# A change to a kernel

A Trainium2 kernel in raw Bass. Each change is traced through the code before it is run; then its result is given, and at the end why.

## The inputs

From the reference program:

~~~python
D_MODEL = 1024
BATCH = 1
SEQ = 256
DEPTH = 1
N_HEADS = 8
QK_NOPE_DIM = 64
QK_ROPE_DIM = 32
V_HEAD_DIM = 64
Q_LORA_RANK = 256
KV_LORA_RANK = 128
ATTN_WIDTH = N_HEADS * V_HEAD_DIM
CONV_WIDTH = 512
CONV_K = 3
N_BRANCH = 2
BRANCH_WIDTH = 512
D_FF = 2816
N_SUB = 3
ROPE_THETA = 10000.0
Q_BLOCK = 128
EPS = 1e-6
IN_COLS = Q_LORA_RANK + KV_LORA_RANK + QK_ROPE_DIM + 3 * CONV_WIDTH + N_BRANCH * D_MODEL
GRID_W = 64
HEAD_DIM_A = 128
N_Q_HEADS_A = 8
N_KV_HEADS_A = 2
HEAD_DIM_B = 64
N_HEADS_PER_DIL = 4
DIL_PAIRS = ((128, 1), (512, 4), (2048, 16))
N_HEADS_B = N_HEADS_PER_DIL * len(DIL_PAIRS)
BAND_BLOCK = 64
N_REL_BUCKETS = 32
REL_MAX_DIST = 1024
D_FF_2 = 4 * D_MODEL
D_PLE = 256
NORM_EPS = 1e-6
NEG_INF = -1e30
SPLIT_SIZES = (
    N_Q_HEADS_A * HEAD_DIM_A,
    N_KV_HEADS_A * HEAD_DIM_A,
    N_KV_HEADS_A * HEAD_DIM_A,
    N_HEADS_B * HEAD_DIM_B,
    N_HEADS_B * HEAD_DIM_B,
    N_HEADS_B * HEAD_DIM_B,
    D_MODEL,
    D_MODEL,
)
def setup_inputs(seed=0):
    out = dict(first_inputs(seed))
    for name, value in second_inputs(seed + 1).items():
        if name != "x":
            out[name + "_2"] = value
    return out
def setup_inputs(seed=0):
    import zlib
    import numpy as np
    out = dict(_drawn_inputs(seed))
    spreads = {}
    factors = {'b_ada': 2.871,
     'q_a_norm': 8.0,
     'kv_a_norm': 8.0,
     'q_norm_nope': 8.0,
     'k_norm_nope': 8.0,
     'q_norm_rope': 8.0,
     'k_norm_rope': 8.0,
     'norm_mix_g_2': 7.644,
     'b_gate_2': 21.684,
     'q_norm_g_2': 8.0,
     'k_norm_g_2': 8.0,
     'norm_ple_g_2': 200.0,
     'norm_mlp_g_2': 5.835,
     'p_2': 3.428,
     'w_ple_gate_2': 4.888,
     'w_ple_2': 3.437}
    for name, (base, spread) in spreads.items():
        noise = np.random.default_rng([zlib.crc32(name.encode()), seed]).standard_normal(out[name].shape)
        drawn = base * np.exp(spread * noise) if base else spread * noise
        out[name] = __import__('jax').numpy.asarray(drawn.astype(out[name].dtype))
    for name, factor in factors.items():
        out[name] = (out[name] * factor).astype(out[name].dtype)
    return out
~~~

## The kernel

This version passes the check below. Parts that the changes do not touch are left out, as marked.

~~~python
from contextlib import ExitStack
import numpy as np
import concourse.bass as bass
from concourse import mybir
from concourse.alu_op_type import AluOpType as ALU
F32, F32R, I32, BF16 = mybir.dt.float32, mybir.dt.float32r, mybir.dt.int32, mybir.dt.bfloat16
FN = mybir.ActivationFunctionType
AXIS = mybir.AxisListType
NR, NS = 4, 4
U = 2048
D, T, NF, NH1 = 1024, 256, 8, 22
EPS = 1e-6
# ... lines 13 to 19 stand in the diff
def down_order(n):
    k, late = range(n - LATE), range(n - LATE, n)
    return [(0, k), (1, k), (0, late), (1, late)] + [(f, range(n)) for f in range(2, 8)]
def unit_list():
# ... lines 24 to 29 left out
    def ada(*ids):
        return ("ada", [("ada", i, 0, 1024) for i in ids])
    def ada_pairs(first, n):
        return [ada(first + i, first + i + 1) for i in range(0, n, 2)]
    def mix(ws, adas, places):
        out = []
        assert len(adas) == len(places)
        for i, w in enumerate(ws):
            out += [a for a, p in zip(adas, places) if p == i]
            out.append(w)
# ... lines 40 to 42 left out
    def nat(m, ranges):
        w = sum(b - a for a, b in ranges)
        ks = U // w
# ... lines 46 to 52 stand in the diff
    ws = [("w", [tile("win", k, f) for k in range(8) for f in range(2)]),
          ("w", [t for k in range(8) for t in (tile("win", k, 2), ("win", k, 384, 416))])]
# ... lines 55 to 85 left out
ADA_1 = [1, 3, 4, 5, 8, 10, 11, 13, 13, 15, 17, 17, 19, 19, 21, 23]
ADA_2 = [0, 4, 4, 4, 13, 14, 15, 19]
# ... lines 88 to 95 stand in the diff
COLS = [("b_ada", 72), ("norm_w", 24), ("q_a", 2), ("kv_a", 1), ("wq", 1), ("wk", 1), ("conv", 12), ("b_gate", 16),
        ("mix_g", 8), ("mlp_g", 8), ("ple_g", 8)]
ROWS = [("q_rope", 32), ("k_rope", 32), ("q_g", 128), ("k_g", 128), ("fin_g", 1024)]
CONS = [("ident", 128), ("ones", 128), ("invn", 4), ("invh", 48), ("invf", 16)]
# ... lines 100 to 103 left out
    out, at = {}, 0
# ... lines 105 to 119 left out
class Issued:
    def __init__(self, ins):
        self.ins = ins
    def then_inc(self, signal, n):
        if self.ins is not None:
            self.ins.then_inc(signal.sem, n)
class Engine:
    def __init__(self, e):
        self.e, self.passed = e, {}
    def wait_ge(self, signal, value):
        if self.passed.get(signal.name, 0) < value:
            self.passed[signal.name] = value
            if self.e is not None:
                self.e.wait_ge(signal.sem, value)
    def activation(self, o, i, func=FN.Copy, **kw):
        return Issued(self.e and self.e.activation(o, i, func, **kw))
    def tensor_tensor(self, *a):
        return Issued(self.e and self.e.tensor_tensor(*a))
    def tensor_scalar(self, *a, **kw):
        return Issued(self.e and self.e.tensor_scalar(*a, **kw))
    def scalar_tensor_tensor(self, *a):
        return Issued(self.e and self.e.scalar_tensor_tensor(*a))
    def tensor_tensor_reduce(self, *a):
        return Issued(self.e and self.e.tensor_tensor_reduce(*a))
    def tensor_reduce(self, *a):
# ... lines 145 to 150 stand in the diff
        return Issued(self.e and self.e.matmul(o, w, m, start=start, stop=stop, skip_group_check=True))
    def transpose(self, o, i, ident):
        return Issued(self.e and self.e.transpose(o, i, ident))
    def dma_start(self, o, i):
        return Issued(self.e and self.e.dma_start(o, i))
class Turn:
    def __init__(self, ap, before):
        self.ap, self.before = ap, before
# ... lines 159 to 172 left out
        for _ in self.bufs:
# ... lines 174 to 178 left out
class Memory:
# ... lines 180 to 194 left out
        self.csil = sb("csil", [128, 1024])[:, :]
        self.junk = sb("junk", [128, 1024], BF16)[:, :]
        self.con = sb("con", [128, NCON])
        self.cols = sb("cols", [128, NC_])
        self.rows = sb("rows", [128, 64])
        self.mod = sb("mod", [128, 72])
        self.acol = sb("acol", [128, 24])
# ... lines 202 to 204 left out
        self.rbc = sb("rbc", [128, T])[:, :]
        self.st_v, self.st_z, self.st_a = (sb(n, [128, 48])[:, :] for n in ("st_v", "st_z", "st_a"))
        self.nst = sb("nst", [128, 3, 2])
        self.fst = sb("fst", [128, 2, 8])
# ... lines 209 to 222 left out
        self.banks = [Buf(ctx.enter_context(nc.psum_tensor(f"bank{i}", [128, 512], F32))[:, :]) for i in range(8)]
# ... lines 224 to 237 left out
    def cc(self, name, i=0, n=1):
        a = OC[name][0] + i
        return self.cols[:, a:a + n]
    def reg(self, kb, n, dt=None):
        assert kb * 256 + n <= RK * 256
        key = (kb, n, dt)
        if key not in self.regs:
            name = f"R{kb}_{n}" + ("" if dt is None else "r")
            self.regs[key] = self.nc.alloc_sbuf_tensor_at(name, [128, n], dt or F32, offset=self.R0 + kb * 1024)
        return self.regs[key][:, :]
# ... lines 248 to 254 left out
    def hk2(self, k):
        return self.h[:, 0, k, :], self.h[:, 1, k, :]
# ... lines 257 to 262 stand in the diff
        return self.reg(36 + 3 * t, 768).rearrange("p (h d) -> p h d", h=8)
    def qrs(self):
# ... lines 265 to 295 left out
    def xn(self, t):
        return self.reg(38 + 4 * t, 1024)
# ... lines 298 to 307 left out
class Program:
# ... lines 309 to 311 left out
    def up(self, name, *events, by=1):
        s = self.m.sema(name)
        s.n += by
        for ev in events:
            self.m.events[ev] = (name, s.n)
        self.own = s, s.n
        return s, by
    def at(self, *event):
        if event not in self.m.events:
            assert self.e.e is None, event
            return self.m.sema("early"), 0
        name, n = self.m.events[event]
        return self.m.sema(name), n
    def last(self):
        return self.own
    def turn(self, *turns):
        for t in turns:
            for event in t.before:
                self.e.wait_ge(*self.at(*event))
class Plan:
    def __init__(self, m):
        self.m, self.steps = m, []
# ... lines 334 to 344 left out
    def add(self, name, *args):
        self.steps.append((name, args))
# ... lines 347 to 363 left out
        for _ in range(0 if self.hold else n):
# ... lines 365 to 397 left out
        before = self.tiles
# ... lines 399 to 420 left out
    def square(self, st, f, permuted=False):
# ... lines 422 to 431 left out
    def token_factor(self, st, on_pool=False):
        bank = self.m.banks[7].take()
        self.add("token_sums", st, bank, self.last_square)
        if self.last_square:
            done(self.last_square, ("sums", st))
        self.add("token_factor", st, bank, on_pool)
# ... lines 438 to 443 stand in the diff
            self.add("diagonal", st, i, g, on_pool)
            diag.append(g)
        return st, bank, diag
    def norm_rows(self, norm, func=FN.Copy):
        st, bank, diag = norm
        for i, g in enumerate(diag):
            self.add("spread", st, i, bank, g)
            done(g, ("spread", st, i))
        self.add("rbc", st, bank, func)
        done(bank, ("rbc", st))
    def hx(self, st, f, permuted=False):
# ... lines 455 to 468 left out
    def glu2(self, st, bk, j, between=None):
        banks = [bk.take(), bk.take()]
# ... lines 471 to 493 left out
        banks = {}
# ... lines 495 to 501 left out
    def residual(self, st, f, bank, nst, permuted=False, shift=None):
# ... lines 503 to 505 left out
        self.hx(nst, f, permuted)
        self.square(nst, f, permuted)
        self.hold = False
        if f == 5 and shift:
            self.add("shift_hi", shift)
            self.add("shift_lo", shift)
# ... lines 512 to 521 stand in the diff
        for _ in range(NR):
            self.load()
        self.add("load_rows")
        for f in range(NF):
            self.add("square_0", f)
            if f:
                self.add("sum_squares_0", f)
        for i in range(2):
            self.add("csil", i, cb[i])
            done(cb[i], ("csil", i))
        self.last_square = None
        norm = self.x_norm("f1")
        self.take_unit()
# ... lines 535 to 547 stand in the diff
            if k:
                self.fill()
# ... lines 550 to 553 left out
            for j in range(8):
                for i in range(2):
                    self.mm(128, "up", "f1", j, k, i, bk[j])
# ... lines 557 to 1054 left out
    def ple(self):
# ... lines 1056 to 1091 left out
        self.add("final_square", 2)
        self.add("final_scaled", 2)
        for k in range(8):
# ... lines 1095 to 1105 stand in the diff
        for half in range(2):
            self.add("last_final", half)
# ... lines 1108 to 1126 left out
class Sync(Program):
    def run(self):
        steps = {"load_c": self.load_c, "load_con": self.load_con, "load": self.load,
# ... lines 1130 to 1138 left out
    def load_con(self):
        m, e = self.m, self.e
        e.dma_start(m.con[:, :], m.cons_in[:, :]).then_inc(*self.up("con_in", ("con",), by=16))
        e.dma_start(m.cols[:, :], m.cols_in[:, :]).then_inc(*self.up("cols_in", ("cols",), by=16))
    def load(self, i):
        m, e = self.m, self.e
        if i >= NR:
            kind, blocks = m.units[i - NR]
            if kind == "ada":
                e.wait_ge(*self.at("ada", blocks[-1][1]))
# ... lines 1149 to 1158 left out
    def load_mask(self):
        m, e = self.m, self.e
        e.wait_ge(*self.at("x", "f1", 7))
# ... lines 1162 to 1211 left out
    def end(self):
        e = self.e
        for i in range(3):
            e.wait_ge(*self.at("out", i))
# ... lines 1216 to 1222 stand in the diff
                 "pv_1": self.pv_1, "branch": self.branch, "bias_table": self.bias_table, "natural": self.natural,
                 "turn_2": self.turn_2, "scores_A": self.scores_a, "turn_pA": self.turn_pa, "pv_A": self.pv_a,
# ... lines 1225 to 1229 left out
        for name, args in self.plan.steps:
            if name in steps:
# ... lines 1232 to 1261 left out
    def spread_c(self, i, bank):
        m, e = self.m, self.e
        e.wait_ge(*self.at("silu_c"))
# ... lines 1265 to 1270 stand in the diff
        b = bank.ap
        e.wait_ge(*self.at("acc", st, NF - 2 if sq else NF - 1))
        if not sq:
# ... lines 1274 to 1276 left out
            ins.then_inc(*self.up("token_sums", ("sums", st)))
# ... lines 1278 to 1284 left out
    def spread(self, st, i, bank, g):
        m, e = self.m, self.e
        e.wait_ge(*self.at("diagonal", st, i))
        e.matmul(bank.ap[:, 128 * i:128 * (i + 1)], m.ones, g.ap[:, 0:128], i == 0, True).then_inc(
            *self.up("factors_spread", ("spread", st, i)))
    def up_tile(self, st, j, k, i, bank):
# ... lines 1291 to 1574 left out
    def last_gate(self, n, k, bank):
        m, e = self.m, self.e
        t, a, b, _ = PLE_PARTS[n]
# ... lines 1578 to 1599 left out
def gain_of(m, st, f):
    if st in ("m1", "f2"):
        i = 8 * SUB[st] + f
        return m.acol[:, i:i + 1]
    return m.cc({"m2": "mix_g", "ml": "mlp_g", "pl": "ple_g"}[st], f)
def hx_tiles(m, st, f, permuted):
    src, (hi, lo) = m.x[:, f, :], m.hk(f)
    return (perm(src), classes(hi), classes(lo)) if permuted else (src, hi, lo)
# ... lines 1608 to 1614 stand in the diff
                 "conv_shift": self.conv_shift, "conv_tap": self.conv_tap, "conv_xs": self.conv_xs, "conv_gate_shift": self.conv_gate_shift,
                 "conv_hi": self.conv_hi, "gate_shift": self.gate_shift, "gate_tanh": self.gate_tanh,
# ... lines 1617 to 1630 left out
    def hi(self, i, w, parts):
# ... lines 1632 to 1639 left out
    def load_x(self):
# ... lines 1641 to 1643 left out
    def silu_c(self):
# ... lines 1645 to 1647 left out
        e.activation(c, c, FN.Silu).then_inc(*self.up("c_silu", ("silu_c",)))
    def csil(self, i, bank):
        m, e = self.m, self.e
        e.wait_ge(*self.at("spread_c", i))
        e.activation(m.csil[:, 512 * i:512 * i + 512], bank.ap).then_inc(*self.up("c_silu", ("csil", i)))
    def square_0(self, f):
        m, e = self.m, self.e
        e.wait_ge(*self.at("x_in", f // 4))
        e.activation(m.reg(36 + f, 256), m.x[:, f, :], FN.Square).then_inc(*self.up("squares", ("square", "f1", f)))
    def square(self, st, f, b, permuted):
# ... lines 1658 to 1666 left out
        e.activation(o, x, FN.Square).then_inc(
            *self.up("squares", ("square", st, f), *([] if f else [("acc", st, 0)])))
    def rbc(self, st, bank, func):
# ... lines 1670 to 1675 stand in the diff
        e.wait_ge(*self.at("ada", k))
        e.activation(m.hk(k)[0], m.reg(44 + k, 256), FN.Identity, bias=m.mod[:, k:k + 1]).then_inc(
            *self.up("h_hi", ("h_hi", k)))
    def hx_hi(self, st, f, permuted):
        m, e = self.m, self.e
        src, hi, _ = hx_tiles(m, st, f, permuted)
        e.wait_ge(*self.at("x", X_OF[st], f))
        if st in ("m1", "f2"):
            e.wait_ge(*self.at("acol", SUB[st]))
        e.activation(hi, src, scale=gain_of(m, st, f)).then_inc(*self.up("h_hi", ("hx_hi", st, f)))
    def shift_hi(self, sub):
        m, e = self.m, self.e
        e.wait_ge(*self.at("ada", 24 * sub + 7))
        shift = m.mod[:, 24 * sub:24 * sub + 8].unsqueeze(2).to_broadcast([128, 8, 2])
        e.activation(m.h[:, 0, :, T:T + 2], shift).then_inc(*self.up("shift_hi", ("shift_hi", sub)))
    def silu(self, st, j, bank, s):
# ... lines 1692 to 1694 left out
        e.activation(s.ap, bank.ap[:, 0:T], FN.Silu).then_inc(*self.up("silu", ("silu", st, j)))
# ... lines 1696 to 1699 left out
    def rope_sin(self, b):
        e = self.e
        e.wait_ge(*self.at("rope_angles"))
        e.activation(b.ap[:, 96:128], b.ap[:, 64:96], FN.Sin).then_inc(*self.up("sines"))
        e.activation(b.ap[:, 128:160], b.ap[:, 64:96], FN.Sin, scale=0.5).then_inc(*self.up("sines", ("rope_sin",)))
# ... lines 1705 to 1710 left out
    def c_square(self, i, q, zb, sq):
# ... lines 1712 to 1715 left out
        e.activation(sq.ap[:, T * (i % 2):T * (i % 2) + T], q.ap, FN.Square, bias=zb.ap[:, 0:1]).then_inc(
# ... lines 1717 to 1737 left out
    def conv_xs(self, i, xs, zx):
        e = self.e
        e.wait_ge(*self.at("conv_shift", i, 0))
        e.activation(xs.ap, xs.ap, FN.Identity, bias=zx.ap[:, 0:1]).then_inc(*self.up("conv_xs", ("conv_xs", i)))
    def conv_tap(self, i, y):
        e = self.e
        e.wait_ge(*self.at("conv_u", i))
        e.wait_ge(*self.at("cols"))
        e.activation(y.ap[:, 0:T], y.ap[:, T:2 * T], scale=self.m.cc("conv", 8 + i)).then_inc(
# ... lines 1747 to 1756 left out
    def exp_ready(self):
        m, e = self.m, self.e
        e.wait_ge(*self.at("con"))
        e.activation(m.smx[0:1, 0, 7:8], m.ones[0:1, 0:1], FN.Exp).then_inc(*self.up("scalar_own"))
    def gate_shift(self, f, i, bank, zb):
# ... lines 1762 to 1764 left out
        e.activation(zb.ap[:, 0:1], bank.ap[:, T:T + 1], scale=0.5).then_inc(*self.up("shift_out", ("gate_shift", f, i)))
    def gate_tanh(self, f, i, q, zb):
# ... lines 1767 to 1770 left out
        e.activation(m.gates1(f)[:, T * i:T * i + T], q.ap, FN.Tanh, scale=0.5, bias=zb.ap[:, 0:1]).then_inc(
# ... lines 1772 to 1780 left out
    def v_out(self, t, v_b):
# ... lines 1782 to 1784 left out
        e.activation(m.v1(t), v_b.ap, scale=m.nf[:, 0, 2 + t:3 + t]).then_inc(*self.up("qkv_out", ("v_out", t)))
# ... lines 1786 to 1789 left out
    def head_squares(self, n, t, b, on_act):
        e = self.e
        if on_act:
# ... lines 1793 to 1795 left out
            e.activation(by_head(b.ap[:, 0:8 * w]), src, FN.Square).then_inc(
# ... lines 1797 to 1838 left out
        e.activation(s.ap, s.ap, FN.Silu, bias=zb.ap[:, 0:1]).then_inc(*self.up("silu", ("gate_silu", st, j)))
# ... lines 1840 to 1868 left out
    def exp_a(self, h, s, p):
# ... lines 1870 to 1872 left out
        for t in range(2):
            e.activation(p.ap[:, 256 * t:256 * t + 256], s.ap[:, 256 * t:256 * t + 256], FN.Exp, scale=-1.0,
                         bias=m[:, t:t + 1], accum_out=m[:, 2 + t:3 + t]).then_inc(
# ... lines 1876 to 1889 left out
        at = 0
        for kind, _, n in B_PARTS[what]:
# ... lines 1892 to 1905 left out
        e.activation(p.ap, s.ap, FN.Exp, scale=-1.0, bias=m[:, 2:3], accum_out=m[:, 4:5]).then_inc(
            *self.up("exp", ("exp_B", n)))
# ... lines 1908 to 1918 left out
    def gate2_tanh(self, f, q):
# ... lines 1920 to 1922 left out
        e.activation(q.ap, q.ap, FN.Tanh, scale=0.5, bias=m.bhalf[:, f:f + 1]).then_inc(
# ... lines 1924 to 1949 left out
    def x_square(self, t, h, b):
# ... lines 1951 to 1954 left out
        e.activation(m.junk[:, 512 * t:512 * t + 512], b.ap, FN.Square, accum_out=m.fst[:, t, h:h + 1]).then_inc(
            *self.up("squares", ("x_square", t, h)))
    def x_out(self, t, h, b):
        m, e = self.m, self.e
        e.activation(m.xn(t)[:, 512 * h:512 * h + 512], b.ap).then_inc(*self.up("x_out", ("x_out", t, h)))
    def ple_tanh(self, n, bank, q):
        m, e = self.m, self.e
        t, a, b, _ = PLE_PARTS[n]
# ... lines 1963 to 1965 left out
        e.activation(q.ap[:, 0:b - a], bank.ap[:, a % 512:a % 512 + b - a], FN.Tanh, scale=m.fst[:, t, 6:7]).then_inc(
            *self.up("gate_tanh", ("ple_tanh", n)))
    def final_square(self, n):
        m, e = self.m, self.e
        t, a, b, c = PLE_PARTS[n]
        e.wait_ge(*self.at("residual_4", n))
        if n < 2:
            e.wait_ge(*self.at("x_square", n, 1))
        else:
            e.wait_ge(*self.at("final_square", n - 2))
        j = 512 * (n % 2)
        e.activation(m.junk[:, j:j + b - a], m.xn(t)[:, a:b], FN.Square, accum_out=m.fst[:, t, c:c + 1]).then_inc(
            *self.up("squares", ("final_square", n)))
    def final(self):
# ... lines 1980 to 1982 left out
        e.wait_ge(*self.at("final_factor", 0))
        o = m.result(0)
        e.activation(o, o, scale=m.nst[:, 1, 0:1]).then_inc(*self.up("final", ("final",)))
    def last_final(self, half):
        m, e = self.m, self.e
        e.wait_ge(*self.at("final_scaled", 1))
        e.wait_ge(*self.at("final_factor", 1))
        o = m.result(1)[:, 256 * half:256 * half + 256]
        e.activation(o, o, scale=m.nst[:, 1, 1:2]).then_inc(*self.up("final_low", ("final_low", half)))
# ... lines 1992 to 1995 left out
class Elementwise(Program):
    def tt(self, o, a, b, op, *events):
        self.e.tensor_tensor(o, a, b, op).then_inc(*self.up(self.steps_done, *events))
    def ts(self, o, a, s1, op0, s2=None, op1=None, *events):
        if op1 is None:
            self.e.tensor_scalar(o, a, s1, None, op0).then_inc(*self.up(self.steps_done, *events))
        else:
            self.e.tensor_scalar(o, a, s1, s2, op0, op1).then_inc(*self.up(self.steps_done, *events))
# ... lines 2004 to 2018 left out
    def diagonal_of(self, st, i, g, s):
# ... lines 2020 to 2023 left out
        e.tensor_scalar(g.ap[:, 0:128], m.ident, m.nst[:, 1, i:i + 1], 1.0 / s, ALU.mult, ALU.mult).then_inc(
            *self.up("diagonal_" + self.steps_done, ("diagonal", st, i)))
class Vector(Elementwise):
    steps_done = "vector_own"
    def run(self):
        steps = {"ada": self.ada, "lo": self.lo, "sum_squares_0": self.sum_squares_0, "sum_squares": self.sum_squares,
# ... lines 2030 to 2046 left out
                 "sum_lo_2": self.sum_lo_2, "residual_2": self.residual_2, "relu_square": self.relu_square, "up_sum": self.up_sum,
# ... lines 2048 to 2054 stand in the diff
                steps[name](*args)
    def ada(self, i, b, n):
        m, e = self.m, self.e
        e.wait_ge(*self.at("unit", i))
        e.wait_ge(*self.at("csil", 0))
        e.wait_ge(*self.at("csil", 1))
        e.wait_ge(*self.at("cols"))
        if self.junk_done:
            e.wait_ge(*self.junk_done)
        e.tensor_tensor_reduce(m.junk, m.raw[:, i % NR, 1024 * b:1024 * (b + 1)], m.csil, 1.0, m.cc("b_ada", n),
                               ALU.mult, ALU.add, m.mod[:, n:n + 1]).then_inc(*self.up("modulation", ("ada", n)))
        self.junk_done = self.last()
    def lo(self, i, w, p):
        m, e = self.m, self.e
        a, b = m.half(w, p)
        e.wait_ge(*self.at("hi", w, p))
        e.tensor_tensor(m.ring[:, w % NS, 1, a:b], m.raw[:, i % NR, a:b], m.ring[:, w % NS, 0, a:b].bitcast(F32),
                        ALU.subtract).then_inc(*self.up("weights_lo", ("lo", w, p)))
    def sum_squares_0(self, f):
        m, e = self.m, self.e
        e.wait_ge(*self.at("square", "f1", f))
        if f > 1:
            e.wait_ge(*self.at("acc", "f1", f - 1))
# ... lines 2078 to 2084 left out
    def token_factor(self, st, bank, on_pool):
        m, e = self.m, self.e
        v, z, a = m.nst[:, 0, :], m.nst[:, 1, :], m.nst[:, 2, :]
        e.wait_ge(*self.at("sums", st))
        sums = bank.ap[:, 256:260].rearrange("p (a b) -> p a b", b=2)[:, :, 0]
        e.tensor_scalar(v, sums, 1.0 / D, EPS, ALU.mult, ALU.add).then_inc(*self.up("variance", ("variance", st)))
# ... lines 2091 to 2110 stand in the diff
    def acol(self, sub, fs):
        m, e = self.m, self.e
        i, n = 8 * sub + fs[0], len(fs)
        c = 24 * sub + 8 + fs[0]
# ... lines 2115 to 2121 stand in the diff
        e.wait_ge(*self.at("rbc", "f1"))
        e.wait_ge(*self.at("acol", 0, k))
        e.scalar_tensor_tensor(m.reg(44 + k, 256), m.x[:, k, :], m.acol[:, k:k + 1], m.rbc, ALU.mult,
                               ALU.mult).then_inc(*self.up("xr", ("xr", k)))
    def h_lo(self, k):
        m, e = self.m, self.e
        hi, lo = m.hk(k)
        e.wait_ge(*self.at("h_hi", k))
        e.scalar_tensor_tensor(lo, m.reg(44 + k, 256), m.mod[:, k:k + 1], hi.bitcast(F32), ALU.add,
                               ALU.subtract).then_inc(*self.up("h_lo", ("h", "f1", k)))
# ... lines 2132 to 2136 left out
    def hid_lo(self, st, j, q):
        e = self.e
        hi, lo = self.m.pair(2 * j)
        e.wait_ge(*self.at("hid_hi", st, j))
        e.tensor_tensor(lo, q.ap, hi.bitcast(F32), ALU.subtract).then_inc(*self.up("hidden_lo", ("hid", st, j)))
    def rope_angles(self, b):
# ... lines 2143 to 2147 left out
        e.tensor_copy(m.posf[:, :], m.posi[:, :]).then_inc(*self.up("vector_own"))
# ... lines 2149 to 2158 left out
        for _ in range(4):
# ... lines 2160 to 2163 left out
        for i, p in enumerate(parts):
            e.wait_ge(*self.last())
            e.scalar_tensor_tensor(r, n, -p, r if i else ang, ALU.mult, ALU.add).then_inc(*self.up("vector_own"))
        e.wait_ge(*self.last())
        e.tensor_scalar(r, r, PI_BELOW, -PI_BELOW, ALU.min, ALU.max).then_inc(*self.up("angles", ("rope_angles",)))
    def rope_table(self, b):
# ... lines 2170 to 2179 left out
        for q in range(2):
# ... lines 2181 to 2185 left out
            e.scalar_tensor_tensor(S[:, :, 0:16], t3(s), -1.0, w2, ALU.mult, ALU.mult).then_inc(*self.up("vector_own"))
            e.tensor_tensor(S[:, :, 16:32], t3(s), w1, ALU.mult).then_inc(*self.up("rope_table", ("rope_table",)))
    def gcol(self, sub, factor):
        m, e = self.m, self.e
        a = 24 * sub + 16
        e.wait_ge(*self.at("ada", a + 7))
        self.ts(m.gcol[:, 8 * sub:8 * sub + 8], m.mod[:, a:a + 8], factor, ALU.mult, None, None, ("gcol", sub))
    def residual(self, st, f, bank):
# ... lines 2194 to 2197 left out
        if wide(f) and st != "m1":
            e.scalar_tensor_tensor(m.x[:, f, :], bank.ap[:, T:2 * T], m.gcol[:, i:i + 1], m.x[:, f, :], ALU.mult,
                                   ALU.add).then_inc(*self.up("vector_own"))
# ... lines 2201 to 2203 left out
    def hx_lo(self, st, f, permuted):
        m, e = self.m, self.e
        src, hi, lo = hx_tiles(m, st, f, permuted)
        e.wait_ge(*self.at("hx_hi", st, f))
        e.scalar_tensor_tensor(lo, src, gain_of(m, st, f), hi.bitcast(F32), ALU.mult, ALU.subtract).then_inc(
            *self.up("h_lo", ("h", st, f)))
    def shift_lo(self, sub):
        m, e = self.m, self.e
        shift = m.mod[:, 24 * sub:24 * sub + 8].unsqueeze(2).to_broadcast([128, 8, 2])
        e.wait_ge(*self.at("shift_hi", sub))
        e.tensor_tensor(m.h[:, 1, :, T:T + 2], shift, m.h[:, 0, :, T:T + 2].bitcast(F32), ALU.subtract).then_inc(
            *self.up("shift_lo", ("shift", sub)))
    def c_scaled(self, i, bank, q):
# ... lines 2217 to 2219 left out
        e.wait_ge(*self.at("rbc", "m1"))
        e.wait_ge(*self.at("c_shift", i))
        e.tensor_tensor(o, bank.ap[0:n, 0:T], m.rbc[0:n, :], ALU.mult).then_inc(*self.up("c_scaled", ("c_scaled", i)))
# ... lines 2223 to 2235 left out
    def c_lo(self, i, c):
        e = self.e
        hi, lo = self.m.pair(16 + 2 * i)
        e.wait_ge(*self.at("c_hi", i))
        e.tensor_tensor(lo, c.ap[:, T * (i % 2):T * (i % 2) + T], hi.bitcast(F32), ALU.subtract).then_inc(
# ... lines 2241 to 2246 left out
    def conv_x(self, i, bank, xs):
# ... lines 2248 to 2250 left out
        e.tensor_tensor(xs.ap, bank.ap[:, 0:T], m.rbc, ALU.mult).then_inc(*self.up("conv_x", ("conv_x", i)))
# ... lines 2252 to 2284 left out
    def conv_lo(self, n, y):
        e = self.e
        hi, lo = self.m.pair(2 * n)
# ... lines 2288 to 2362 left out
    def o_lo_1(self, hp, bank):
        e = self.e
        hi, lo = self.m.pair(28 + 2 * hp)
# ... lines 2366 to 2379 left out
    def merged_lo(self, f, q):
        e = self.e
        hi, lo = self.m.pair(8 + 2 * f)
# ... lines 2383 to 2504 left out
    def o_lo_a(self, h, o):
        e = self.e
        hi, lo = self.m.pair(2 * h)
# ... lines 2508 to 2529 left out
    def normal_b(self, n, p):
        e, m = self.e, self.m.smx[:, n % 4, :]
        e.wait_ge(*self.at("exp_B", n))
        e.reciprocal(m[:, 5:6], m[:, 4:5]).then_inc(*self.up("vector_own"))
        e.wait_ge(*self.last())
        e.tensor_scalar(p.ap, p.ap, m[:, 5:6], None, ALU.mult).then_inc(*self.up("normal", ("normal_B", n)))
    def o_lo_b(self, t, o):
# ... lines 2537 to 2539 left out
        e.tensor_tensor(m.OB(1)[:, :, c], o.ap.rearrange("p (a n) -> p a n", a=2)[:, :, c],
                        m.OB(0)[:, :, c].bitcast(F32), ALU.subtract).then_inc(*self.up("o_lo", ("o_B", t)))
    def gate2_in(self, f, bank, q):
        m, e = self.m, self.e
        self.turn(q)
        e.wait_ge(*self.at("rbc", "m2"))
        e.wait_ge(*(self.at("gate_a", f) if f < 8 else self.at("gate_b", f - 8)))
        e.tensor_tensor(q.ap, bank.ap[:, 0:T], m.rbc, ALU.mult).then_inc(*self.up("gate_in", ("gate2_in", f)))
# ... lines 2548 to 2563 left out
    def sum_lo_2(self, f, p):
        e = self.e
        hi, lo = self.m.pair(2 * f)
        e.wait_ge(*self.at("sum_hi_2", f))
        e.tensor_tensor(lo, p.ap, hi.bitcast(F32), ALU.subtract).then_inc(*self.up("hidden_lo", ("sum_lo_2", f)))
# ... lines 2569 to 2586 left out
    def hid2_lo(self, half, f, q):
# ... lines 2588 to 2590 left out
        e.tensor_tensor(dst[:, :, 1, :], q.ap.rearrange("p (t n) -> p t n", t=2), dst[:, :, 0, :].bitcast(F32),
                        ALU.subtract).then_inc(*self.up("hidden_lo", ("hid2", half, f)))
    def p_lo(self):
        m, e = self.m, self.e
        hi, lo = m.p_pair()
        e.wait_ge(*self.at("p_hi"))
        e.tensor_tensor(lo, m.reg(32, 512), hi.bitcast(F32), ALU.subtract).then_inc(*self.up("p_lo", ("p_lo",)))
    def down_scaled(self, half, f, bank, q):
        m, e = self.m, self.e
        self.turn(q)
        e.wait_ge(*self.at("rbc", "ml"))
        e.wait_ge(*self.at("down", half, f))
        src = bank.ap[:, 0:T]
        if wide(f):
            e.wait_ge(*self.at("down_out", half, f))
            e.tensor_tensor(q.ap, src, q.ap, ALU.add).then_inc(*self.up("vector_own"))
            e.wait_ge(*self.last())
            src = q.ap
        e.tensor_tensor(q.ap, src, m.rbc, ALU.mult).then_inc(
# ... lines 2610 to 2631 left out
    def ple_gated(self, n, bank, q):
        e = self.e
        t, a, b, _ = PLE_PARTS[n]
# ... lines 2635 to 2639 left out
    def residual_4(self, n, q):
        m, e = self.m, self.e
        t, a, b, _ = PLE_PARTS[n]
# ... lines 2643 to 2645 left out
        e.scalar_tensor_tensor(x, q.ap[:, 0:b - a], 0.5, x, ALU.mult, ALU.add).then_inc(
            *self.up("x", ("residual_4", n)))
    def final_scaled(self, n):
        m, e = self.m, self.e
        t, a, b, _ = PLE_PARTS[n]
        e.wait_ge(*self.at("final_gain"))
# ... lines 2652 to 2676 stand in the diff
        e.wait_ge(*self.at("final_gain"))
        e.wait_ge(*self.at("final_factor", 1))
        e.scalar_tensor_tensor(m.result(1)[:, c], m.xn(1)[:, c], m.nst[:, 1, 1:2], m.fin_row()[:, c], ALU.mult,
                               ALU.mult).then_inc(*self.up("final_high", ("final_high", half)))
# ... lines 2681 to 2690 stand in the diff
        for n in range(3):
            e.wait_ge(*self.last())
            self.tt(a, z, z, ALU.mult)
            e.wait_ge(*self.last())
            self.tt(a, a, v, ALU.mult)
            e.wait_ge(*self.last())
            self.ts(a, a, -0.5, ALU.mult, 1.5, ALU.add)
            e.wait_ge(*self.last())
            self.tt(z, z, a, ALU.mult, *([event] if n == 2 else []))
    def token_factor(self, st, bank, on_pool):
# ... lines 2701 to 2704 left out
    def diagonal(self, st, i, g, on_pool):
        if on_pool:
            self.diagonal_of(st, i, g, 1.0)
    def c_factors(self, kn, ko):
# ... lines 2709 to 2721 left out
        e.tensor_tensor(m.nf[:, 1, :], m.nf[:, 0, :], m.nf[:, 0, :], ALU.mult).then_inc(*self.up("c_factors", ("nf",)))
# ... lines 2723 to 2731 left out
def program(nc, *args):
    with ExitStack() as ctx:
# ... lines 2734 to 2741 left out
        def _(e):
            Sync(m, plan, e).run()
        @block.tensor
        def _(e):
            Tensor(m, plan, e).run()
        @block.scalar
        def _(e):
            Scalar(m, plan, e).run()
        @block.vector
        def _(e):
            Vector(m, plan, e).run()
        @block.gpsimd
        def _(e):
            Gpsimd(m, plan, e).run()
def host_constants():
# ... lines 2757 to 2761 left out
    one = np.concatenate([np.asarray(c[n], f) for n, _ in CONS], 1)
# ... lines 2763 to 2781 left out
    return one, np.concatenate([np.asarray(d[n], f) for n, _ in CONS2], 1)
# ... lines 2783 to 2786 left out
def host_layout(v):
# ... lines 2788 to 2802 left out
    at = 0
    for _, blocks in units:
# ... lines 2805 to 2814 left out
    cols = {
# ... lines 2816 to 2823 left out
    one, two = host_constants()
# ... lines 2825 to 2832 left out
def kernel(**inputs):
# ... lines 2834 to 2837 left out
    args = [nc.dram_tensor(n, a.shape, mybir.dt.from_np(a.dtype), kind="ExternalInput").ap() for n, a in arrays.items()]
    args.append(nc.dram_tensor("scratch", (12, 64 * 768), F32, kind="Internal").ap())
    args.append(nc.dram_tensor("out", (2, 128, D), F32, kind="ExternalOutput").ap())
# ... lines 2841 to 2843 left out
~~~

## The check

Each version is built for the chip and then run in the instruction-level simulator with its race detector on. The run must end, and the outputs must be finite and agree with the reference within bounds. A version can fail by a data race, a semaphore race, a deadlock, NaN or inf, wrong values, a read of memory that it has not written, or a refusal by the build. The simulator fills memory that was never written with NaN and refuses most reads of bytes that still belong to an earlier tile.

## Change 1, to the kernel above

~~~diff
--- before.py
+++ after.py
@@ -13,7 +13,8 @@
 RK = 58
 BIG = 3.0e38
 LATE = 2
-Z_SCALE = -256.0 / 3.0
+ROOT = (-5.14707395, 10.81122484, -12.007881, 8.99704939)
+Z_SCALE = 1.0 / 0.27372368
 PI_BELOW = float(np.nextafter(np.float32(np.pi), np.float32(0)))
 SCALE_1 = 96.0 ** -0.5
 SCALE_A = 128.0 ** -0.5
@@ -46,7 +47,7 @@
         return [("w", [(m, k, a, b) for k in range(k0, k0 + ks) for a, b in ranges]) for k0 in range(0, 8, ks)]
     out = []
     for k in range(8):
-        out.append(ada(k, 8 + k))
+        out.append(ada(8 + k, k))
         out.append(("w", [t for j in range(8) for t in (tile("w13a", k, j), tile("w13a", k, 22 + j))]))
     ws = ffn_up("w13a", range(8, 22)) + chunks(down("w2a", 22))
     out += mix(ws, ada_pairs(16, 8) + ada_pairs(32, 8) + ada_pairs(24, 8) + ada_pairs(40, 8), ADA_1)
@@ -88,8 +89,9 @@
 ADA_3 = [5, 6, 9, 17]
 PACE, AHEAD, KEEP = 4, 3, 2
 TAKE_AFTER = (1, 2, 3)
+IDLE = (8, 6, 10)
 SUMS_AT = (1, 3)
-PLE_PARTS = [(0, 0, 512, 2), (1, 0, 512, 2), (0, 512, 1024, 3), (1, 512, 768, 3), (1, 768, 1024, 4)]
+PLE_PARTS = [(0, 0, 512, 2), (1, 0, 512, 2), (0, 512, 1024, 3), (1, 512, 768, 3), (1, 768, 1024, None)]
 STEP_1, STEP_A, STEP_B = 7, 11, 10.5
 HEADS_AT, KEYS_AT, ATTENTION_AT = (37, 53), 75, 70
 TURN_K, TURN_Q, TURN_B = (20, 10), (13, 7), (3, 10)
@@ -145,6 +147,8 @@
         return Issued(self.e and self.e.tensor_reduce(*a))
     def tensor_copy(self, *a):
         return Issued(self.e and self.e.tensor_copy(*a))
+    def memset(self, *a):
+        return Issued(self.e and self.e.memset(*a))
     def reciprocal(self, *a):
         return Issued(self.e and self.e.reciprocal(*a))
     def matmul(self, o, w, m, start, stop):
@@ -257,6 +261,8 @@
     def half(self, w, p):
         n = self.widths[self.wunits[w]]
         return n * p // 2, n * (p + 1) // 2
+    def zeros(self):
+        return self.reg(0, 128)
     def qnat(self, t):
         return self.reg(28 + 3 * t, 768).rearrange("p (h d) -> p h d", h=8)
     def knat(self, t):
@@ -438,6 +444,8 @@
         return bank
     def x_norm(self, st, on_pool=False):
         bank = self.token_factor(st, on_pool)
+        if st == "f1":
+            self.add("keep_busy", 1)
         diag = []
         for i in range(2):
             g = self.m.tq.take()
@@ -512,10 +520,12 @@
     def first_ffn(self):
         m = self.m
         B, tq = m.banks, m.tq
+        self.add("zeros")
         self.add("load_x")
         self.add("load_c")
         self.add("load_con")
         self.add("silu_c")
+        self.add("keep_busy", 0)
         cb = [B[i].take() for i in range(2)]
         for i in range(2):
             self.add("spread_c", i, cb[i])
@@ -535,13 +545,14 @@
         self.flush()
         self.take_unit()
         self.norm_rows(norm)
+        self.add("keep_busy", 2)
         bk = [b.take() for b in B]
         for k in range(8):
             if k:
                 self.take_unit()
                 self.flush()
                 self.take_unit()
-            self.add("acol", 0, (k,))
+            self.add("acol_0", k)
             self.add("xr", k)
             self.fill()
             self.add("h_hi", k)
@@ -1095,11 +1106,12 @@
             self.add("last_gate", 3, k, gates[1])
         gated(3, second[1], gates[1])
         self.add("final_square", 3)
+        self.add("final_partial", 0)
         self.add("final_factor", 0)
+        self.add("final_partial", 1)
         for k in range(8):
             self.add("last_gate", 4, k, gates[2])
         gated(4, second[1], gates[2])
-        self.add("final_square", 4)
         self.add("final")
         self.add("store")
         self.add("final_factor", 1)
@@ -1216,7 +1228,7 @@
         e.wait_ge(*self.at("scratch"))
 class Tensor(Program):
     def run(self):
-        steps = {"spread_c": self.spread_c, "token_sums": self.token_sums, "spread": self.spread, "up": self.up_tile,
+        steps = {"spread_c": self.spread_c, "keep_busy": self.keep_busy, "token_sums": self.token_sums, "spread": self.spread, "up": self.up_tile,
                  "up2": self.up2, "down": self.down, "down_1": self.down_1, "down_2": self.down_2,
                  "down_3": self.down_3, "project": self.project, "c_sums": self.c_sums, "queries": self.queries,
                  "keys": self.keys, "turn_heads": self.turn_heads, "scores_1": self.scores_1, "turn_1": self.turn_1,
@@ -1265,6 +1277,12 @@
         e.wait_ge(*self.at("con"))
         c = m.reg(52, 1024)[0:1, 512 * i:512 * i + 512]
         e.matmul(bank.ap, m.ones[0:1, :], c, True, True).then_inc(*self.up("c_spread", ("spread_c", i)))
+    def keep_busy(self, n):
+        m, e = self.m, self.e
+        e.wait_ge(*self.at("zeros"))
+        z = m.zeros()
+        for _ in range(IDLE[n]):
+            e.matmul(m.banks[6].ap[:, 0:128], z, z, True, True)
     def token_sums(self, st, bank, sq):
         m, e = self.m, self.e
         self.turn(bank)
@@ -1608,7 +1626,7 @@
 B_PARTS = {"kB0": [("k", 0, 4)], "kqB": [("k", 4, 2), ("q", 4, 2)], "qB0": [("q", 0, 4)]}
 class Scalar(Program):
     def run(self):
-        steps = {"exp_ready": self.exp_ready, "hi": self.hi, "load_x": self.load_x, "silu_c": self.silu_c, "csil": self.csil, "square_0": self.square_0, "rbc": self.rbc, "h_hi": self.h_hi,
+        steps = {"exp_ready": self.exp_ready, "hi": self.hi, "load_x": self.load_x, "silu_c": self.silu_c, "csil": self.csil, "square_0": self.square_0, "rbc": self.rbc, "acol_0": self.acol_0, "h_hi": self.h_hi,
                  "silu": self.silu, "hid_hi": self.hid_hi, "rope_sin": self.rope_sin, "hx_hi": self.hx_hi,
                  "square": self.square, "shift_hi": self.shift_hi, "c_shift": self.c_shift,
                  "c_square": self.c_square, "c_hi": self.c_hi, "c_sums_out": self.c_sums_out,
@@ -1670,6 +1688,13 @@
         m, e = self.m, self.e
         e.wait_ge(*self.at("spread", st, 1))
         e.activation(m.rbc, bank.ap[:, 0:T], func).then_inc(*self.up("factors_ready", ("rbc", st)))
+    def acol_0(self, k):
+        m, e = self.m, self.e
+        w = m.cc("norm_w", k)
+        e.wait_ge(*self.at("cols"))
+        e.wait_ge(*self.at("ada", 8 + k))
+        e.activation(m.acol[:, k:k + 1], m.mod[:, 8 + k:9 + k], FN.Identity, scale=w, bias=w).then_inc(
+            *self.up("first_scales", ("acol", 0, k)))
     def h_hi(self, k):
         m, e = self.m, self.e
         e.wait_ge(*self.at("xr", k))
@@ -2048,7 +2073,7 @@
                  "hid2_lo": self.hid2_lo, "p_lo": self.p_lo, "down_scaled": self.down_scaled,
                  "residual_3": self.residual_3, "final_gain": self.final_gain, "ple_factor": self.ple_factor,
                  "ple_gated": self.ple_gated, "residual_4": self.residual_4, "final_scaled": self.final_scaled,
-                 "final_factor": self.final_factor, "last_final": self.last_final}
+                 "final_partial": self.final_partial, "final_factor": self.final_factor, "last_final": self.last_final}
         self.junk_done = None
         for name, args in self.plan.steps:
             if name in steps:
@@ -2091,20 +2116,22 @@
         if not on_pool:
             e.wait_ge(*self.last())
             self.rsqrt(v, z, a, ("factor", st))
-    def rsqrt(self, v, z, a, event):
+    def rsqrt(self, v, z, a, event, one=False):
         e = self.e
         self.ts(z.bitcast(I32), v.bitcast(I32), -0.5, ALU.mult, 1597463007.0, ALU.add)
-        for n in range(2):
+        e.wait_ge(*self.last())
+        if one:
+            e.scalar_tensor_tensor(a, z, v, z, ALU.mult, ALU.mult).then_inc(*self.up("vector_own"))
             e.wait_ge(*self.last())
+        else:
             self.tt(a, z, z, ALU.mult)
             e.wait_ge(*self.last())
             self.tt(a, a, v, ALU.mult)
             e.wait_ge(*self.last())
-            if n == 0:
-                e.scalar_tensor_tensor(z, a, 3.0, z, ALU.subtract, ALU.mult).then_inc(*self.up("vector_own"))
-        e.scalar_tensor_tensor(a, a, 40.0 / 3.0, a, ALU.subtract, ALU.mult).then_inc(*self.up("vector_own"))
-        e.wait_ge(*self.last())
-        e.scalar_tensor_tensor(z, a, 80.0, z, ALU.add, ALU.mult).then_inc(*self.up("vector_own", event))
+        for n in range(3):
+            e.scalar_tensor_tensor(v, v if n else a, ROOT[n], a, ALU.add, ALU.mult).then_inc(*self.up("vector_own"))
+            e.wait_ge(*self.last())
+        e.scalar_tensor_tensor(z, v, ROOT[3], z, ALU.add, ALU.mult).then_inc(*self.up("vector_own", event))
     def diagonal(self, st, i, g, on_pool):
         if not on_pool:
             self.diagonal_of(st, i, g, Z_SCALE)
@@ -2115,7 +2142,7 @@
         e.wait_ge(*self.at("cols"))
         e.wait_ge(*self.at("ada", c + n - 1))
         e.scalar_tensor_tensor(m.acol[:, i:i + n], m.mod[:, c:c + n], 1.0, m.cc("norm_w", i, n), ALU.add,
-                               ALU.mult).then_inc(*self.up("scales", ("acol", sub, fs[0]) if n == 1 else ("acol", sub)))
+                               ALU.mult).then_inc(*self.up("scales", ("acol", sub)))
     def xr(self, k):
         m, e = self.m, self.e
         e.wait_ge(*self.at("x_in", k // 4))
@@ -2652,25 +2679,31 @@
         e.wait_ge(*self.at("residual_4", n))
         e.tensor_tensor(m.result(t)[:, a:b], m.xn(t)[:, a:b], m.fin_row()[:, a:b], ALU.mult).then_inc(
             *self.up("last_scaled", ("final_scaled", n)))
-    def final_factor(self, t):
-        m, e = self.m, self.e
-        f, (v, z, a) = m.fst[:, t, :], (m.nst[:, i, t:t + 1] for i in range(3))
+    def final_partial(self, t):
+        m, e = self.m, self.e
+        f = m.fst[:, t, :]
         e.wait_ge(*self.at("ple_factor"))
         e.wait_ge(*self.at("final_square", t))
+        if t:
+            e.wait_ge(*self.at("final_square", 3))
+            self.tt(f[:, 2:3], f[:, 2:3], f[:, 3:4], ALU.add)
+            e.wait_ge(*self.last())
+        self.ts(f[:, 5:6], f[:, 2:3], 1.0 / D, ALU.mult, EPS, ALU.add)
+    def final_factor(self, t):
+        m, e = self.m, self.e
+        f, (v, z, a) = m.fst[:, t, :], (m.nst[:, i, t:t + 1] for i in range(3))
+        e.wait_ge(*self.last())
         if t == 0:
-            self.ts(f[:, 5:6], f[:, 2:3], 1.0 / D, ALU.mult, EPS, ALU.add)
+            e.wait_ge(*self.at("final_square", 2))
+            e.scalar_tensor_tensor(v, f[:, 3:4], 1.0 / D, f[:, 5:6], ALU.mult, ALU.add).then_inc(
+                *self.up("vector_own"))
         else:
-            e.wait_ge(*self.at("final_square", 3))
-            self.tt(f[:, 5:6], f[:, 2:3], f[:, 3:4], ALU.add)
-            e.wait_ge(*self.last())
-            self.ts(f[:, 5:6], f[:, 5:6], 1.0 / D, ALU.mult, EPS, ALU.add)
-        e.wait_ge(*self.last())
-        e.wait_ge(*self.at("final_square", 4 if t else 2))
-        c = PLE_PARTS[4 if t else 2][3]
-        e.scalar_tensor_tensor(v, f[:, c:c + 1], 1.0 / D, f[:, 5:6], ALU.mult, ALU.add).then_inc(
-            *self.up("vector_own"))
-        e.wait_ge(*self.last())
-        self.rsqrt(v, z, a, ("final_factor", t))
+            _, b, c, _ = PLE_PARTS[4]
+            x = m.xn(1)[:, b:c]
+            e.tensor_tensor_reduce(m.junk[:, b:c], x, x, 1.0 / D, f[:, 5:6], ALU.mult, ALU.add, v).then_inc(
+                *self.up("vector_own"))
+        e.wait_ge(*self.last())
+        self.rsqrt(v, z, a, ("final_factor", t), True)
     def last_final(self, half):
         m, e = self.m, self.e
         c = slice(512 + 256 * half, 768 + 256 * half)
@@ -2681,10 +2714,13 @@
 class Gpsimd(Elementwise):
     steps_done = "pool_own"
     def run(self):
-        steps = {"token_factor": self.token_factor, "diagonal": self.diagonal, "c_factors": self.c_factors}
+        steps = {"zeros": self.zeros, "token_factor": self.token_factor, "diagonal": self.diagonal,
+                 "c_factors": self.c_factors}
         for name, args in self.plan.steps:
             if name in steps:
                 steps[name](*args)
+    def zeros(self):
+        self.e.memset(self.m.zeros(), 0.0).then_inc(*self.up("zeros", ("zeros",)))
     def rsqrt(self, v, z, a, event):
         e = self.e
         self.ts(z.bitcast(I32), v.bitcast(I32), -0.5, ALU.mult, 1597463007.0, ALU.add)
~~~

### Trace

1. Hunks in order.
- Constants: `ROOT` is new; `Z_SCALE` goes from -256/3 to 1/0.27372368.
- `unit_list`: `ada(k, 8 + k)` becomes `ada(8 + k, k)`.
- `IDLE`; `PLE_PARTS[4]` loses its column 4.
- `Engine.memset`; `Memory.zeros()` is `reg(0, 128)`, 512 bytes a partition at R0.
- Plan: `zeros`, `keep_busy` 0, 1, 2, `acol_0`, `final_partial` 0 and 1; `final_square 4` is gone.
- Tensor: `keep_busy` writes `banks[6]`, columns 0 to 127.
- Scalar: `acol_0` writes `m.acol[:, k]`, semaphore `first_scales`.
- Vector: new polynomial in `rsqrt`, which now overwrites `v`; `acol` event name; `final_partial` and `final_factor`.
- Gpsimd: `zeros` memset, semaphore `zeros`.

2. Polynomial. Let a = z²v, near 1. The trips give v = (a+R0)a, then (v+R1)a, then (v+R2)a, and z = (v+R3)z. That is a⁴ - 5.14707a³ + 10.81122a² - 12.00788a + 8.99705. At a = 1 it is -4.14707 + 10.81122 = 6.66415, less 12.00788 = -5.34373, plus 8.99705 = 3.65332. Times 0.27372368 this is 1.000000. Slope: 4 - 15.44122 + 21.62245 - 12.00788 = -1.82665, scaled -0.50000, the slope of a^(-1/2). A quartic on the few percent around 1 left by the bit-trick seed is accurate enough.

3. Does the scale reach the consumer? `diagonal_of` multiplies by `1.0 / s`, with s = `Z_SCALE`, so by 0.27372368. It cancels 3.65332. The sign was negative before and is positive now; the same expression handles both. `final_gain` and `ple_factor` have their bodies left out; whether they use `Z_SCALE` by name cannot be seen.

4. Is the overwritten `v` needed later? In `token_factor`, `v` is `m.nst[:, 0, :]`; the Pool path does not call the Vector `rsqrt`. In `final_factor` it is `m.nst[:, 0, t]`, rewritten each call. No printed line reads `v` afterwards; other callers are left out.

5. Waits in `rsqrt`. After `self.ts` there is `e.wait_ge(*self.last())`. The `one` branch issues one instruction and waits; the other issues two with waits. Each of the three polynomial trips waits. The last instruction reads `v`, waited for, and the earlier z, also waited for. With `one`, `scalar_tensor_tensor(a, z, v, z, mult, mult)` takes `v` as a pointer scalar; both callers pass `m.nst[:, 0, t:t+1]`, one column. Every same-engine read after write is guarded, as the Trainium skill's VectorE page demands, because the DRAIN does not make it safe.

6. Unit order. For k = 0 the blocks are 8, 0. The Sync load waits for `("ada", blocks[-1][1])`, now `("ada", 0)`. Were block 1 run before block 0, the slot would be freed early. The step that emits `ada(i, b, n)` is left out; the old order had the same relation of last block to last event, and the swap keeps it if blocks go in list order. `acol_0(k)` waits `ada 8+k`; `h_hi(k)` waits `ada k`. The later units keep their order, so `("ada", c + n - 1)` in `acol` is unchanged.

7. `acol_0`: Identity of scale·in + bias with both w gives w·mod + w = (1 + mod)·w, the old value. Both operands are `[128, 1]` fp32 in SBUF, legal for ScalarE. `xr(k)` waits `("acol", 0, k)`, now on `first_scales`, value k+1. Cycle? Scalar's `acol_0(k)` needs only `cols` and `ada 8+k`; Vector runs that `ada` at the `flush` after `take_unit`, before `xr(k)`. Scalar reaches it after `rbc`, which needs PE `spread`, which needs `diagonal`, earlier on Vector. For k = 4, Scalar's earlier `h_hi(3)` needs `xr(3)`, earlier on Vector; for k = 7 likewise with 6. No cycle. The renamed event `("acol", sub)` still matches the wait in `hx_hi`.

8. `zeros`. The memset fills 128 partitions by 128 fp32, exactly what each matmul reads as weight and moving operand. `keep_busy` waits `("zeros",)`. Who else writes R0 early? Printed users are `reg(36+f)`, `reg(44+k)` and `reg(52, 1024)`, all above. The hidden pairs, `pair(2*j)`, may lie at R0, but their writers follow `up` matmuls, later on PE than all of `keep_busy`. The Trainium skill's TensorE page says matmuls start and end in program order, so an `up` completion covers these reads, and through the PE wait covers the memset. Placement of the `tq` buffers is left out.

9. Bank 6. `cb` uses banks 0 and 1, the sums bank 7. Nothing printed reads bank 6 until the first FFN's outputs. `keep_busy(2)` precedes the k = 0 `up` matmuls on PE, so those overwrite zeros in order. The clears of `first_mm` touch bank 6 only, with no group open. The 24 matmuls carry no increment and nobody needs one. A 128-column fp32 output fits a bank.

10. `final_partial(0)`: f5 = f2/D + EPS after `final_square 0`. `final_factor(0)` follows directly on Vector, so `last()` is that write; it adds f3/D after `final_square 2`. `final_partial(1)` waits squares 1 and 3, makes f2 = f2 + f3, waits, then writes f5. Scalar's square 3 needs only `residual_4 3`, earlier on Vector, so no deadlock.

11. `final_factor(1)` reads `xn(1)[:, 768:1024]`, written by `residual_4(4)` on Vector. Does anything guard it? `gated(4, ...)` comes before it, and no other Vector step printed lies between (`final` is Scalar's, `store` is not in the printed Vector steps). So `last()` is the `x` increment of `residual_4(4)`. f5 was written earlier, before `ple_gated(4)`, under `vector_own`. VectorE is strict FIFO, and the skill's VectorE page says one intervening op already removes the stale read; the wait on a later completion closes it.

12. Its `junk` output is `[:, 768:1024]`. `final_square 1` wrote 512 to 1023; `final_partial(1)` waited for it. Square 3 writes 512 to 767 and square 2 writes 0 to 511, disjoint. The arguments match `ada`'s form: init f5, scale 1/D, sum into `v`, giving total/D + EPS.

13. Column `None` of `PLE_PARTS[4]`: `final_square` with n = 4 is no longer added, and `final_factor` discards it. The only printed wait on `("final_square", 4)` is removed. Scalar's `last_final` waits `final_factor 1`, whose event `rsqrt` still records.

14. Weighing. No printed line gives a fault. The riskiest new access is the Vector reduction over `xn(1)[:, 768:1024]` and f5, closed by `e.wait_ge(*self.last())` at the head of `final_factor`. Remaining doubt is in left-out users of `Z_SCALE` and of `v`, which would show as wrong values. The forecast is a pass.

Verdict before the run: it passes the check (chance of passing: 85 in 100).

### Result

The version passed the check. It also gave the right result on a Trainium2 chip.

## Why change 1 passed

A near version read memory that it had not written, or went out of bounds:

~~~text
RuntimeError: Attempt to read data for sbuf tensor sb_fst (id: 26) accessed memory that's uninitialized
~~~

From that version to this one (the hunks that bear on the fault; 14 others are left out):

~~~diff
--- before.py
+++ after.py
@@ -1097,9 +1107,10 @@
         gated(3, second[1], gates[1])
         self.add("final_square", 3)
+        self.add("final_partial", 0)
         self.add("final_factor", 0)
+        self.add("final_partial", 1)
         for k in range(8):
             self.add("last_gate", 4, k, gates[2])
         gated(4, second[1], gates[2])
-        self.add("final_square", 4)
         self.add("final")
         self.add("store")
@@ -2050,5 +2074,5 @@
                  "residual_3": self.residual_3, "final_gain": self.final_gain, "ple_factor": self.ple_factor,
                  "ple_gated": self.ple_gated, "residual_4": self.residual_4, "final_scaled": self.final_scaled,
-                 "final_factor": self.final_factor, "last_final": self.last_final}
+                 "final_partial": self.final_partial, "final_factor": self.final_factor, "last_final": self.last_final}
         self.junk_done = None
         for name, args in self.plan.steps:
@@ -2656,16 +2680,14 @@
         e.tensor_tensor(m.result(t)[:, a:b], m.xn(t)[:, a:b], m.fin_row()[:, a:b], ALU.mult).then_inc(
             *self.up("last_scaled", ("final_scaled", n)))
-    def final_variance(self, t):
-        m, e = self.m, self.e
-        f, c = m.fst[:, t, :], PLE_PARTS[4 if t else 2]
+    def final_partial(self, t):
+        m, e = self.m, self.e
+        f = m.fst[:, t, :]
         e.wait_ge(*self.at("ple_factor"))
         e.wait_ge(*self.at("final_square", t))
-        if t == 0:
-            self.ts(f[:, 5:6], f[:, 2:3], 1.0 / D, ALU.mult, EPS, ALU.add)
-        else:
+        if t:
             e.wait_ge(*self.at("final_square", 3))
-            self.tt(f[:, 5:6], f[:, 2:3], f[:, 3:4], ALU.add)
+            self.tt(f[:, 2:3], f[:, 2:3], f[:, 3:4], ALU.add)
             e.wait_ge(*self.last())
-            self.ts(f[:, 5:6], f[:, 5:6], 1.0 / D, ALU.mult, EPS, ALU.add)
+        self.ts(f[:, 5:6], f[:, 2:3], 1.0 / D, ALU.mult, EPS, ALU.add)
     def final_factor(self, t):
         m, e = self.m, self.e
@@ -2674,12 +2696,11 @@
         if t == 0:
             e.wait_ge(*self.at("final_square", 2))
-            e.scalar_tensor_tensor(v, f[:, 2 + 0:3], 0.0, f[:, 5:6], ALU.mult, ALU.add).then_inc(
+            e.scalar_tensor_tensor(v, f[:, 3:4], 1.0 / D, f[:, 5:6], ALU.mult, ALU.add).then_inc(
                 *self.up("vector_own"))
         else:
-            _, c0, c1, _ = PLE_PARTS[4]
-            x = m.xn(1)[:, c0:c1]
-            e.wait_ge(*self.at("residual_4", 4))
-            e.tensor_tensor_reduce(m.junk[:, 768:768 + c1 - c0], x, x, 1.0 / D, f[:, 5:6], ALU.mult, ALU.add,
-                                   v).then_inc(*self.up("vector_own"))
+            _, b, c, _ = PLE_PARTS[4]
+            x = m.xn(1)[:, b:c]
+            e.tensor_tensor_reduce(m.junk[:, b:c], x, x, 1.0 / D, f[:, 5:6], ALU.mult, ALU.add, v).then_inc(
+                *self.up("vector_own"))
         e.wait_ge(*self.last())
         self.rsqrt(v, z, a, ("final_factor", t), True)
~~~

The place most easily broken is column 5 of `m.fst[:, t, :]`. In both versions `final_factor` reads `f[:, 5:6]`: as the second input for t = 0, as the initial value of the reduction for t = 1.

The near version defined `final_variance`, the only printed writer of that column. Its plan went from `self.add("final_square", 3)` straight to `self.add("final_factor", 0)`, and its printed step table had `"final_factor"` but no entry for the writer. The method therefore never ran. The message names `sb_fst` as uninitialized; column 5 at t = 0 is the likely read, since the message gives no column. `f[:, 2:3]`, the other `fst` input there, had been written by Scalar's `final_square` 0.

This version adds `self.add("final_partial", 0)` and `self.add("final_partial", 1)`, each ahead of its `final_factor`, and registers `"final_partial": self.final_partial`. That method ends with `self.ts(f[:, 5:6], f[:, 2:3], 1.0 / D, ...)`, and the wait on `self.last()` in `final_factor` follows it.

The deciding rule comes from the message and the code: the bytes read here need an executed writer, and a method that no other method calls runs only if it is both in the plan and in the engine's `steps`. The near t = 0 line also multiplied column 2 by 0.0 instead of adding column 3, so part 2's sum would be lost (not run past the error).

The trace in hindsight. Steps 10 and 11 decided it: they follow f5 from `final_partial` to both reads.

False, step 10: "square 3 needs only `residual_4 3`". `final_square(3)` also waits `("final_square", 1)`, earlier on Scalar; still no cycle. False, step 5: "both callers" of the `one` form. One printed call passes `True`, run for t = 0 and 1. Inexact, step 7: "The renamed event `("acol", sub)`". That name already served every call with n > 1; only the separate name for n == 1 was dropped, so the wait in `hx_hi` still matches.

The sum 3.65332, slope -0.50000 and 24 idle matmuls recount correctly.

Left-out lines carried step 6 (block order), step 7 (`take_unit`), step 8 (`tq` buffers, `pair`) and step 11 (the body of `gated`, so which increment `last()` names). The pass settles the doubts over `Z_SCALE` and `v` for this input, and the chip run agrees.

To carry over. When a computation is split into a new step method of a plan-driven kernel, check that the method is both added to the plan before its reader and listed in the engine's `steps`. Then match each column the reader takes to an executed write.
